# A change to a kernel

A Trainium2 kernel in raw Bass for eight cores. Each change is traced through the code before it is run; then its result is given, and at the end why.

## The inputs

From the reference program:

~~~python
D_MODEL = 2048
BATCH = 8
SEQ = 2048
DEPTH = 1
HEAD_DIM = 128
N_HEADS_SB = 8
N_HEADS_FOX = 8
D_SB = N_HEADS_SB * HEAD_DIM
D_FOX = N_HEADS_FOX * HEAD_DIM
D_FF = -(-8 * D_MODEL // (3 * 256)) * 256
Q_BLOCK = 128
RMS_EPS = 1e-6
SPLIT_SIZES = (D_SB, D_SB, D_SB, D_FOX, D_FOX, D_FOX, N_HEADS_FOX, D_MODEL, D_MODEL)
SPLIT_POINTS = (D_SB, 2 * D_SB, 3 * D_SB,
                3 * D_SB + D_FOX, 3 * D_SB + 2 * D_FOX, 3 * D_SB + 3 * D_FOX,
                3 * D_SB + 3 * D_FOX + N_HEADS_FOX,
                3 * D_SB + 3 * D_FOX + N_HEADS_FOX + D_MODEL)
D_IN = 3 * D_SB + 3 * D_FOX + N_HEADS_FOX + 2 * D_MODEL
kernel_name = "hybrid_stickbreak_forgetting_gated_block"
def setup_inputs(seed: int = 0) -> dict:
    key = jax.random.key(seed)
    ks = jax.random.split(key, 14)
    f32 = jnp.float32
    def dense(k, fan_in, fan_out):
        return jax.random.normal(k, (DEPTH, fan_in, fan_out), f32) * (fan_in ** -0.5)
    def gain(k):
        return 1.0 + 0.02 * jax.random.normal(k, (DEPTH, D_MODEL), f32)
    return {
        "x": jax.random.normal(ks[0], (BATCH, SEQ, D_MODEL), f32),
        "norm_mix_pre": gain(ks[1]),
        "norm_mix_post": gain(ks[2]),
        "w_in": dense(ks[3], D_MODEL, D_IN),
        "b_forget": 3.0 + 0.1 * jax.random.normal(ks[4], (DEPTH, N_HEADS_FOX), f32),
        "w_branch_sb": dense(ks[5], D_SB, D_MODEL),
        "w_branch_fox": dense(ks[6], D_FOX, D_MODEL),
        "w_out": dense(ks[7], D_MODEL, D_MODEL),
        "norm_ffn_pre": gain(ks[8]),
        "norm_ffn_post": gain(ks[9]),
        "w_ffn_gate": dense(ks[10], D_MODEL, D_FF),
        "w_ffn_up": dense(ks[11], D_MODEL, D_FF),
        "w_ffn_down": dense(ks[12], D_FF, D_MODEL),
    }
~~~

## The kernel

This version passes the check below. Parts that the changes do not touch are left out, as marked.

~~~python
import itertools
import numpy as np
import ml_dtypes
from contextlib import ExitStack
import concourse.bass as bass
import concourse.mybir as mybir
from concourse.bass_utils import run_bass_kernel_spmd
F32 = mybir.dt.float32
BF16 = mybir.dt.bfloat16
AF = mybir.ActivationFunctionType
ALU = mybir.AluOpType
D = 2048
S = 2048
NH = 8
DH = 128
DFF = 5632
DIN = 10248
KC = D // 128
FC = DFF // 128
NB = S // 128
NCH = S // 512
EPS = 1e-6
# ... lines 23 to 28 left out
class Res:
    __slots__ = ("name", "w", "rs")
    def __init__(self, name):
        self.name = name
        self.w = None
        self.rs = {}
# ... lines 35 to 39 left out
class Eng:
    def __init__(self, kb, name):
        self.kb = kb
# ... lines 43 to 48 left out
    def wait(self, ev):
        sem, val = ev
        if self.waited.get(sem, 0) >= val:
            return
        self.prog.append(("w", sem, val))
        self.waited[sem] = val
    def tick(self):
        if self.count >= EPOCH:
            self.sem = self.kb.new_sem("e_" + self.name)
            self.own_sems.add(self.sem)
            self.count = 0
        self.count += 1
        return (self.sem, self.count)
    def replay(self, eng):
        for it in self.prog:
            if it[0] == "w":
                eng.wait_ge(it[1], it[2])
            else:
                _, calls, sem, inc = it
# ... lines 68 to 74 left out
class KB:
# ... lines 76 to 84 left out
    def new_sem(self, name):
        self.nsem += 1
        return self.stack.enter_context(self.nc.semaphore(f"{name}_{self.nsem}"))
    def dsem(self, name):
        return DSem(self.new_sem("d_" + name))
    @staticmethod
    def _deps(reads, writes):
        evs = []
        for r in reads:
            if r.w is not None:
                evs.append(r.w)
        for r in writes:
            if r.w is not None:
                evs.append(r.w)
            for s, v in r.rs.items():
                evs.append((s, v))
        return evs
    @staticmethod
    def _commit(ev, reads, writes):
        s, v = ev
        for r in reads:
            if r.rs.get(s, 0) < v:
                r.rs[s] = v
        for r in writes:
            r.w = ev
            r.rs = {}
    def op(self, E, meth, kw, reads=(), writes=()):
        return self.group(E, [(meth, kw)], reads, writes)
    def group(self, E, calls, reads=(), writes=()):
        for ev in self._deps(reads, writes):
            if E is self.pe and ev[0] in E.own_sems:
                continue
            E.wait(ev)
        ev = E.tick()
        E.prog.append(("o", list(calls), ev[0], 1))
        self._commit(ev, reads, writes)
        return ev
    def dma(self, Q, ds, out, in_, reads=(), writes=(), gate=()):
        for r in gate:
            if r.w is not None:
                Q.wait(r.w)
        return self.dma_multi(Q, ds, [(out, in_)], reads, writes)
    def turn(self, Q, ds, out, in_, reads=(), writes=()):
        return self.dma_multi(Q, ds, [(out, in_)], reads, writes, "dma_start_transpose")
    def dma_multi(self, Q, ds, pairs, reads=(), writes=(), meth="dma_start"):
        for ev in self._deps(reads, writes):
            Q.wait(ev)
        Q.prog.append(("o", [(meth, dict(out=o, in_=i)) for o, i in pairs], ds.sem, 16))
        ds.count += 16 * len(pairs)
        ev = (ds.sem, ds.count)
        self._commit(ev, reads, writes)
        return ev
class Alloc:
# ... lines 138 to 147 left out
    def release(self, m):
        keep = []
        for it in self.live:
            (self.dead if it[0] >= m else keep).append(it)
        self.live = keep
        self.top = m
    def kill(self, res):
        keep = []
        for it in self.live:
            (self.dead if it[2] is res else keep).append(it)
        self.live = keep
    def register(self, off, end, res):
        for (o, e, r) in self.dead:
            if o < end and off < e:
                evs = list(r.rs.items())
                if r.w is not None:
                    evs.append(r.w)
                for s_, v in evs:
                    if res.rs.get(s_, 0) < v:
                        res.rs[s_] = v
        self.live.append((off, end, res))
    def alloc(self, name, shape, dtype):
        nbytes = int(np.prod(shape[1:])) * (2 if dtype == BF16 else 4)
        off = (self.top + 63) // 64 * 64
        assert off + nbytes <= self.LIMIT, f"SBUF overflow allocating {name}: {off + nbytes - self.LIMIT} over"
        self.top = off + nbytes
        self.last_off = off
        self.last_end = off + nbytes
        self.n += 1
        return self.nc.alloc_sbuf_tensor_at(f"{name}_{self.n}", shape, dtype, offset=off)
class Filler:
    def __init__(self, items, total):
        self.items = list(items)
        self.n = len(self.items)
        self.total = max(1.0, float(total))
        self.done = 0.0
        self.out = 0
    def tick(self, w=1.0):
        self.done += w
        want = min(self.n, int(self.n * self.done / self.total + 1e-6))
        while self.out < want:
            self.items[self.out]()
            self.out += 1
    def burst(self, k):
        while k > 0 and self.out < self.n:
            self.items[self.out]()
            self.out += 1
            k -= 1
    def flush(self):
        self.burst(self.n)
class Slot:
    def __init__(self, kb, name, shape, dtype, dma=False):
        self.t = kb.al.alloc(name, shape, dtype)
        self.r = Res(name)
        kb.al.register(kb.al.last_off, kb.al.last_end, self.r)
        self.ds = kb.dsem(name) if dma else None
        self.kb = kb
        self.name = name
        self.off = kb.al.last_off
    def view(self, shape, dtype):
        kb = self.kb
        kb.al.n += 1
        return kb.nc.alloc_sbuf_tensor_at(f"{self.name}_v{kb.al.n}", shape, dtype, offset=self.off)
def build_nc(debug=None, upto=99):
    nc = bass.Bass("TRN2", target_bir_lowering=False)
    G = {}
    G["xT"] = nc.dram_tensor("xT", [D, S], F32, kind="ExternalInput").ap()
    G["xq"] = nc.dram_tensor("xq", [NCH, 128, KC, 512], F32, kind="ExternalInput").ap()
    G["wqkv_t"] = nc.dram_tensor("wqkv_t", [48, 128, KC, 128], F32, kind="ExternalInput").ap()
    G["wf_t"] = nc.dram_tensor("wf_t", [128, KC, 8], F32, kind="ExternalInput").ap()
    G["wg_t"] = nc.dram_tensor("wg_t", [32, 128, KC, 128], F32, kind="ExternalInput").ap()
    G["wb_t"] = nc.dram_tensor("wb_t", [KC, 128, 2 * NH, 128], F32, kind="ExternalInput").ap()
    G["wo_t"] = nc.dram_tensor("wo_t", [KC, 128, KC, 128], F32, kind="ExternalInput").ap()
    G["wgu_s"] = nc.dram_tensor("wgu_s", [FC // 2, 2, 128, 4096], F32, kind="ExternalInput").ap()
    G["wfd_t"] = nc.dram_tensor("wfd_t", [KC, 128, FC, 128], F32, kind="ExternalInput").ap()
    G["gains_d"] = nc.dram_tensor("gains", [128, 4 * KC], F32, kind="ExternalInput").ap()
    G["bf_d"] = nc.dram_tensor("bfg", [128, 128], F32, kind="ExternalInput").ap()
    G["cbf_d"] = nc.dram_tensor("cbf", [128, 4 * 128], BF16, kind="ExternalInput").ap()
    G["cf_d"] = nc.dram_tensor("cf32", [128, 2 * 128], F32, kind="ExternalInput").ap()
    G["outT"] = nc.dram_tensor("outT", [D, S], F32, kind="ExternalOutput").ap()
    G["OTs"] = nc.dram_tensor("OTs", [2 * NH, DH, S], BF16).ap()
# ... lines 229 to 234 stand in the diff
    G["dbg"] = None
    if debug is not None:
        G["dbg"] = {k: nc.dram_tensor("dbg_" + k, shp, dt, kind="ExternalOutput").ap()
                    for k, (shp, dt) in debug.items()}
    with ExitStack() as top:
        arena = top.enter_context(nc.sbuf_tensor("arena", [128, 212736], mybir.dt.uint8))
        kb = KB(nc, top)
        kb.al = Alloc(nc)
        banks = []
        pairs = []
        for i in range(4):
            t = top.enter_context(nc.psum_tensor(f"ps{i}", [128, 1024], F32))
            r = (Res(f"ps{2 * i}"), Res(f"ps{2 * i + 1}"))
            pairs.append((t, r))
            banks.append((t[:, 0:512], r[0]))
            banks.append((t[:, 512:1024], r[1]))
        _emit(nc, kb, banks, pairs, G, upto)
        with nc.Block() as block:
            @block.sync
            def _(e):
                kb.sp.replay(e)
            @block.tensor
            def _(e):
                kb.pe.replay(e)
            @block.scalar
            def _(e):
                kb.act.replay(e)
            @block.vector
            def _(e):
                kb.dve.replay(e)
            @block.gpsimd
            def _(e):
                kb.pool.replay(e)
    return nc
def _emit(nc, kb, banks, pairs, G, upto):
    PE, ACT, DVE, POOL, SP = kb.pe, kb.act, kb.dve, kb.pool, kb.sp
    al = kb.al
    xT = G["xT"]
    wqkv_t, wf_t, wg_t, wb_t, wo_t = G["wqkv_t"], G["wf_t"], G["wg_t"], G["wb_t"], G["wo_t"]
    wfd_t = G["wfd_t"]
    gains_d, bf_d, cbf_d, cf_d, outT = G["gains_d"], G["bf_d"], G["cbf_d"], G["cf_d"], G["outT"]
    xq = G["xq"]
    OTs, mixs, hs, ffs, dbg = G["OTs"], G["mixs"], G["hs"], G["ffs"], G["dbg"]
    final_events = []
    cbf = Slot(kb, "cbf", [128, 4 * 128], BF16, dma=True)
# ... lines 280 to 282 left out
    ones_bf = cbf.t[:, 0:128]
    nstrict_bf = cbf.t[:, 128:256]
    nincl_bf = cbf.t[:, 256:384]
    ident_bf = cbf.t[:, 384:512]
    tri_f = cf.t[:, 0:128]
    ones_f = cf.t[:, 128:256]
    TH = 1024
    rstd2 = Slot(kb, "rstd2", [128, TH], F32)
    rstdm = Slot(kb, "rstdm", [128, TH], F32)
    m_u = al.mark()
    uT = Slot(kb, "uT", [128, KC, S], BF16)
    uR = [[Res(f"uT{c}_{j}") for j in range(4)] for c in range(NCH)]
    for r_ in sum(uR, []):
        al.register(uT.off, uT.off + KC * S * 2, r_)
    m_w = al.mark()
    biasT = Slot(kb, "biasT", [128, NCH, NH, NB], F32)
    def finish():
        last = {}
        for sem, val in final_events:
            last[sem] = max(val, last.get(sem, 0))
        for ev in last.items():
            SP.wait(ev)
    def rstd_from_banks(bank_ids, dst_t, dst_r, col0, tmp):
        for i, bi in enumerate(bank_ids):
            bt, br = banks[bi]
            sl = slice(col0 + i * 512, col0 + (i + 1) * 512)
            kb.op(DVE, "tensor_scalar", dict(out=tmp.t[:, 0:512], in0=bt[:, :], scalar1=1.0 / D, scalar2=EPS,
                                             op0=ALU.mult, op1=ALU.add), writes=[br, tmp.r])
            kb.op(ACT, "activation", dict(out=tmp.t[:, 0:512], in_=tmp.t[:, 0:512], func=AF.Ln), writes=[tmp.r])
            kb.op(ACT, "activation", dict(out=dst_t[:, sl], in_=tmp.t[:, 0:512], func=AF.Exp, scale=-0.5),
                  reads=[tmp.r], writes=[dst_r])
# ... lines 314 to 319 left out
    NW = 6
    wbf = [Slot(kb, f"wbf{j}", [128, KC, 128], BF16, dma=True) for j in range(NW)]
    wseq = [(kind, i, j) for i in range(NH) for kind in range(2) for j in (1, 2, 0)]
    ring = banks[2:5]
    pring = banks[0:2]
    bSO = banks[5]
    cnt = {"r": 0, "p": 0, "o": 0, "so": 0, "w": 0}
    def take():
        b_ = ring[cnt["r"] % 3]
        cnt["r"] += 1
        return b_
    def ptake():
        b_ = pring[cnt["p"] % 2]
        cnt["p"] += 1
        return b_
    def load_w(upto_n, after=()):
        while cnt["w"] < min(len(wseq), upto_n):
# ... lines 337 to 339 left out
            dst = wbf[n % NW]
            kb.dma(POOL, dst.ds, dst.t[:, :, :], wqkv_t[kind * 24 + j * 8 + i], writes=[dst.r], gate=after)
    def mk_qkv(par):
        sets = []
        for kind in range(2):
# ... lines 345 to 347 left out
            sets.append((q_, k_, v_))
            for sl in (q_, k_, v_):
                sl.c = [Res(f"{sl.name}c{c}") for c in range(NCH)]
                for r_ in sl.c:
                    al.register(sl.off, sl.off + (NB * 260 if sl is v_ else 2 * S), r_)
            kb.op(POOL, "memset", dict(ap=v_.t[:, :, 128:130], constant=1.0), writes=v_.c)
        return sets
    def rs_of(q):
        sl = (rstdm, rstd2)[q // 2]
        return sl.t[:, (q % 2) * 512:(q % 2) * 512 + 512], sl.r
    def evict(dst_ap, dst_r, bank, tc, kind):
        bt, br_ = bank
        rs, rr = rs_of(tc)
        if kind == 0:
            kb.op(DVE, "scalar_tensor_tensor", dict(out=dst_ap, in0=bt, scalar=SCALE, in1=rs, op0=ALU.mult,
                                                    op1=ALU.mult), reads=[rr], writes=[br_, dst_r])
        elif kind == 1:
            kb.op(DVE, "tensor_tensor", dict(out=dst_ap, in0=bt, in1=rs, op=ALU.mult), reads=[rr], writes=[br_, dst_r])
        else:
            cs = rcol.t[:, 4 * tc:4 * tc + 4].unsqueeze(2).broadcast_to([128, 4, 128])
            kb.op(DVE, "tensor_tensor", dict(out=dst_ap, in0=bt, in1=cs, op=ALU.mult), reads=[rcol.r],
                  writes=[br_, dst_r])
    def proj_tile(n, tc):
        kind, i, j = wseq[n]
        w = wbf[n % NW]
        dst = qkv[i % 2][kind][j]
        st_ = {}
        def half(hf_):
            def f():
                if hf_ == 0:
                    st_["b"] = ptake()
                bt, br_ = st_["b"]
                ks = range(8 * hf_, 8 * hf_ + 8)
                kb.group(PE, [("matmul", dict(out=bt[:, :], lhsT=w.t[:, k, :],
                                              rhs=uT.t[:, k, tc * 512:(tc + 1) * 512],
                                              start=(k == 0), stop=(k == KC - 1))) for k in ks],
                         reads=[w.r] + uR[tc], writes=[br_])
                if hf_ == 1:
                    evict(dst.t[:, tc * 512:(tc + 1) * 512], dst.c[tc], (bt[:, :], br_), tc, j)
            return f
        def vhalf(hf_):
            def f():
                if hf_ == 0:
                    st_["b"] = ptake()
                bt, br_ = st_["b"]
                for a in (2 * hf_, 2 * hf_ + 1):
                    t0 = tc * 512 + a * 128
                    kb.group(PE, [("matmul", dict(out=bt[:, a * 128:(a + 1) * 128], lhsT=uT.t[:, k, t0:t0 + 128],
                                                  rhs=w.t[:, k, :], start=(k == 0), stop=(k == KC - 1)))
                                  for k in range(KC)],
                             reads=[w.r] + uR[tc], writes=[br_])
                if hf_ == 1:
                    evict(dst.t[:, 4 * tc:4 * tc + 4, 0:128], dst.c[tc], (bt.rearrange("p (a b) -> p a b", a=4), br_), tc, j)
# ... lines 401 to 414 left out
    def norm_piece(tc, j):
        bt, br = banks[6 + tc % 2]
# ... lines 417 to 429 left out
        sl = (rstdm, rstd2)[tc // 2]
        rstd_from_banks([6 + tc % 2], sl.t, sl.r, (tc % 2) * 512, tmp1)
    def norm_col(tc):
        rs, rr = rs_of(tc)
        bt, br = banks[4]
# ... lines 435 to 482 left out
    load_w(2, after=[xs[1].r])
    load_w(3, after=[xs[3].r])
    load_w(4, after=[xs[5].r])
    load_w(5, after=[xs[7].r])
# ... lines 487 to 489 left out
        for it in t_:
# ... lines 491 to 506 left out
    for it in seq:
# ... lines 508 to 525 left out
    NKE, NWT = 6, 11
    Wb = [Slot(kb, f"W{i}", [128, 512], BF16) for i in range(4)]
    WT = [Slot(kb, f"WT{i}", [128, 4, 128], BF16, dma=True) for i in range(NWT)]
    be = [Slot(kb, f"be{i}", [128, 512], BF16) for i in range(NKE)]
# ... lines 530 to 538 left out
    for qb in range(NB):
        hi = (qb + 1) * 128
        n = hi
        while hi > 0:
            lo = max(0, hi - 512)
# ... lines 544 to 548 left out
    def sb_A(g, par, qb, n, lo, hi):
        qT, kT, V = qkv[par][0]
        w = hi - lo
        b_, k_, i_, w_, wt = be[g % NKE], ke[g % NKE], In[0], Wb[g % 4], WT[g % NWT]
# ... lines 553 to 558 left out
        kb.group(PE, calls, reads=[qT.c[qb // 4], cbf.r] + kT.c[lo // 512:(hi - 1) // 512 + 1], writes=[zr])
# ... lines 560 to 563 left out
    def sb_S(g, qb, n, lo, hi):
        w = hi - lo
        b_, k_, i_, w_, wt = be[g % NKE], ke[g % NKE], In[0], Wb[g % 4], WT[g % NWT]
# ... lines 567 to 573 left out
    def sb_B(g, hh, par, qb, n, lo, hi):
# ... lines 575 to 578 left out
        nb = (hi - lo) // 128
# ... lines 580 to 593 left out
    def acc(j):
        bt, br_ = banks[6 + j // 2]
# ... lines 596 to 605 left out
        kb.group(PE, calls, reads=[kT.c[b // 4], qT.c[c], cbf.r], writes=[rz])
# ... lines 607 to 620 left out
        kb.group(PE, calls, reads=[V.c[b // 4], p.r], writes=brs)
# ... lines 622 to 647 left out
    def tiles(ns, tcs, then=None):
        out = []
        for n in ns:
            kind, _, j = wseq[n]
# ... lines 652 to 675 left out
    def at(off, name, shape, dtype, dma=False):
        al.top = off
        end = off + int(np.prod(shape[1:])) * (2 if dtype == BF16 else 4)
        for o, e, r in al.live:
            assert not (o < end and off < e), (name, r.name)
        return Slot(kb, name, shape, dtype, dma=dma)
    def gate_tile(w, tc, bi):
        bt, br_ = banks[bi]
        def half(hf_):
            def f():
                kb.group(PE, [("matmul", dict(out=bt[:, :], lhsT=w.t[:, k, :], rhs=uT.t[:, k, tc * 512:(tc + 1) * 512],
                                              start=(k == 0), stop=(k == KC - 1)))
                              for k in range(8 * hf_, 8 * hf_ + 8)], reads=[w.r] + uR[tc], writes=[br_])
            return f
        return [half(0), half(1)]
    def load_A(c):
        for j, src in ((0, wg_t[c]), (1, wg_t[KC + c]), (2, wb_t[c])):
            dst = wg[c % 2][j]
            kb.dma(POOL, dst.ds, dst.t[:, :, :], src, writes=[dst.r])
    wob = G["wob"]
    wob_ds = kb.dsem("wob")
# ... lines 697 to 699 left out
    for i in range(NH):
# ... lines 701 to 704 left out
        fl = Filler(items, 2 * 22)
# ... lines 706 to 752 left out
    for sl in [OT1] + wg[0] + wg[1]:
# ... lines 754 to 758 left out
    NQ = S // 512
    mix_res = [[Res(f"mix{c}_{q}") for q in range(NQ)] for c in range(KC)]
    h_res = [[Res(f"h{c}_{q}") for q in range(NQ)] for c in range(KC)]
    ff_res = [[Res(f"ff{c}_{q}") for q in range(NQ)] for c in range(KC)]
# ... lines 763 to 768 left out
    def at(off_kb, name, shape, dtype, dma=False):
        return at_b(base + int(off_kb * 1024), name, shape, dtype, dma=dma)
    def drop(*slots):
        for s_ in slots:
            al.kill(s_.r)
    stores = {}
    def st2(sl, kind="p"):
        key = sl.name.replace("mh", "fl") if kind == "p" else sl.name
        if (key, kind) not in stores:
            stores[(key, kind)] = kb.dsem("st_" + kind + key)
        return stores[(key, kind)]
    def stat_mm(bi, sq_ap, sq_res, c):
        sb_t, sb_r = banks[bi]
# ... lines 782 to 788 left out
    for rr in mgR:
        for r_ in rr:
            al.register(merged.off, merged.off + KC * TH * 2, r_)
    WO = 156.75
    named = {}
    def sat(off, name, shape, dtype):
        sl = at(off, name, shape, dtype)
        if name not in named:
            named[name] = kb.dsem(name)
        sl.ds = named[name]
# ... lines 799 to 815 left out
    nb = {"a": 0, "w": 0}
    def P5(hf, filler):
        for c in range(KC):
            wgs, wgf, wb = wg[c % 2]
            first = hf == 0 and c == 0
# ... lines 821 to 827 left out
            def gates(tc):
                q = 2 * hf + tc
                tsl = slice(q * 512, (q + 1) * 512)
# ... lines 831 to 834 left out
            def gpost(tc):
                rs, rr = rs_of(2 * hf + tc)
# ... lines 837 to 880 left out
    def load_wo(c):
        dst = wo[nb["w"] % 3]
        nb["w"] += 1
        kb.dma(SP, dst.ds, dst.t[:, :, :], wob[c], reads=[wob_r], writes=[dst.r])
    def WOUT(hf, filler, bset):
        pend = []
# ... lines 887 to 889 left out
        for c in range(KC):
            w = wo[(w0 + c) % 3]
            parts = [range(0, 12), range(12, 16)] if c == 0 else [range(0, 16)]
            bb = [banks[bset[(n + tc) % len(bset)]] for tc in range(2)]
            for ks in parts:
                for tc in range(2):
                    bt, br_ = bb[tc]
# ... lines 897 to 902 left out
            for tc in range(2):
                bt, br_ = bb[tc]
# ... lines 905 to 918 left out
    def hpass_items(hf, sbank0, xh, mh, sqh):
        jobs = [(c, tc) for c in range(KC) for tc in range(2)]
        NJ = len(jobs)
# ... lines 922 to 925 left out
        def load(n):
            if n < NJ:
                c, tc, q, tsl = where(n)
# ... lines 929 to 931 left out
        def make(n):
            c, tc, q, tsl = where(n)
# ... lines 934 to 943 left out
        def stat(n):
            c, tc, q, tsl = where(n)
# ... lines 946 to 948 left out
            def f():
                LA = 2 if len(xh) < 7 else 5
                if n == 0:
                    for x_ in range(LA):
                        load(x_)
                load(n + LA)
                if n < NJ:
                    make(n)
                if 1 <= n <= NJ:
                    square(n - 1)
                if 3 <= n:
                    stat(n - 3)
# ... lines 961 to 965 left out
    FORM_B = {1: 0, 5: 1, 2: 2, 3: 3, 4: 4, 6: 5, 7: 6}
    def u2_items(hf, Ft, FR, hb):
# ... lines 968 to 973 left out
        def mk(k):
            def f():
                if len(hb) > 1:
                    load(k + 1)
                pr = hb[k % len(hb)]
                for i, sl in enumerate(pr):
                    r = k + 8 * i
                    kb.op(DVE, "scalar_tensor_tensor",
                          dict(out=sl.t[:, :], in0=sl.t[:, :], scalar=gains.t[:, 2 * KC + r:2 * KC + r + 1],
                               in1=rstd2.t[:, :], op0=ALU.mult, op1=ALU.mult),
                          reads=[gains.r, rstd2.r], writes=[sl.r])
                B11, B12 = pr[0].t[:, 0:512], pr[0].t[:, 512:1024]
                B21, B22 = pr[1].t[:, 0:512], pr[1].t[:, 512:1024]
                rr = [pr[0].r, pr[1].r]
                for p, a_, b_, op in ((1, B11, B22, ALU.add), (5, B22, None, None), (2, B11, None, None),
                                      (3, B12, B22, ALU.subtract), (4, B21, B11, ALU.subtract),
                                      (6, B11, B12, ALU.add), (7, B21, B22, ALU.add)):
                    dst = Ft.t[:, FORM_B[p], k, :]
                    if b_ is None:
                        kb.op(ACT, "activation", dict(out=dst, in_=a_, func=AF.Copy), reads=rr, writes=[FR[FORM_B[p]]])
                    else:
                        kb.op(DVE, "tensor_tensor", dict(out=dst, in0=a_, in1=b_, op=op), reads=rr,
                              writes=[FR[FORM_B[p]]])
                if len(hb) == 1:
                    load(k + 1)
            return f
# ... lines 1000 to 1003 left out
        for i, r_ in enumerate(FR):
            al.register(Ft.off + 8192 * i, Ft.off + 8192 * (i + 1), r_)
        return Ft, FR
    nofill = Filler([], 1)
    N0 = 12
    FORM_A = {1: (0, 3, ALU.add), 5: (0, 1, ALU.add), 2: (2, 3, ALU.add), 3: (0, None, None), 4: (3, None, None),
# ... lines 1010 to 1018 left out
    def pre_make(j):
        for x, p in enumerate(PORD):
            a_, b_, op = FORM_A[p]
            dst = pf[(7 * j + x) % 6]
# ... lines 1023 to 1032 left out
    fl = Filler([(lambda j: (lambda: pre_make(j // 2) if j % 2 == 1 else None))(j) for j in range(2 * N0)], 2 * N0)
# ... lines 1034 to 1046 left out
    xh = [sat(WO + 2 * i, f"xh{i}", [128, 512], F32) for i in range(4)]
# ... lines 1048 to 1051 left out
    fl = Filler(hp0[:-1], 30)
# ... lines 1053 to 1062 left out
    for r_ in sum(uR, []):
# ... lines 1064 to 1068 left out
    F = [mkF(0, "F0"), None]
# ... lines 1070 to 1072 left out
    dring_ds = [kb.dsem(f"formd{i}") for i in range(8)]
    def mk_dring():
        out = [at(92 + 2 * i, f"formd{i}", [128, 8, 128], BF16) for i in range(8)]
        for sl, ds in zip(out, dring_ds):
# ... lines 1077 to 1086 left out
    for si, seg in enumerate(segs):
# ... lines 1088 to 1109 left out
    def load_stage(s_, now):
        m, i, hs_ = sets[s_]
        sl = stage[slot_of[s_]]
        kb.dma(SP, sl.ds, sl.t[:, :, :].rearrange("p a b -> p (a b)"), wgu_s[i, m], writes=[sl.r])
        ready[s_] = now + (4 if len(hs_) == 2 else 7)
    def produce(now, most):
        while npr[1] < len(prodD):
            s_, p = prodD[npr[1]]
            if not freeD or use_at[(s_, p)] > now + 16 or (s_ > nS[0] and now < dring_from[0]):
                break
            npr[1] += 1
            j = freeD.pop(0)
            dst = dring[j]
            held[(s_, p)] = (dst, j)
            kb.dma(SP, dst.ds, dst.t[:, :, :].rearrange("p a b -> p (a b)"), fd[sets[s_][1], PORD.index(p)],
                   reads=[fd_res[sets[s_][1]][PORD.index(p)]], writes=[dst.r])
        k_ = 0
        while npr[0] < len(prodS):
# ... lines 1128 to 1132 left out
            j = freeS.pop(0)
            sl, dst = stage[slot_of[s_]], formw[j]
            held[(s_, p)] = (dst, j)
            a_, b_, op = FORM_A[p]
            o = dst.t[:, :, :].rearrange("p a b -> p (a b)")
            if b_ is None:
                kb.op(ACT, "activation", dict(out=o, in_=sl.t[:, a_, :], func=AF.Copy), reads=[sl.r], writes=[dst.r])
            else:
                k_ += 1
                kb.op(DVE, "tensor_tensor", dict(out=o, in0=sl.t[:, a_, :], in1=sl.t[:, b_, :], op=op),
                      reads=[sl.r], writes=[dst.r])
            if p == PORD[-1]:
                if s_ == nS[1] - 1:
                    drop(stage[1])
# ... lines 1147 to 1154 left out
    fl = Filler(u2_items(0, F[0][0], F[0][1], hb) + pre_items, KC - 1)
    WOUT(1, fl, [0, 1, 2, 3])
    fl.flush()
    al.kill(merged.r)
    for rr in mgR:
        for r_ in rr:
            al.kill(r_)
    drop(*wo, *hb[0], *hb[1], *mixst, *sqm, tmpB)
    sg = [at(164 + 2 * i, f"sg{i}", [128, 512], F32) for i in range(4)] + [None] * 4
    hb1 = [[at(172 + 4 * j, f"hbx{j}", [128, TH], F32, dma=True) for j in range(2)]]
    snap = [[at(180 + 6 * h + 2 * j, f"sn{h}_{j}", [128, 512], F32) for j in range(3)] for h in range(2)]
    aout = [at(192 + i, f"ao{i}", [128, 512], BF16, dma=True) for i in range(4)]
    xh = [sat(108 + 2 * i, f"xh{i}", [128, 512], F32) for i in range(7)]
# ... lines 1168 to 1171 left out
    def evict_gu(s_, p, h):
        m, i, hs_ = sets[s_]
        par = (s_ % 2) if len(hs_) == 1 else h
        bi = par
        P, R, X = banks[0 + bi], banks[2 + bi], banks[4 + (h if len(hs_) == 2 else 0)]
        sn = snap[par]
        if p in (5, 2, 1):
            src = {5: P, 2: R, 1: X}[p]
            dst = sn[{1: 0, 2: 1, 5: 2}[p]]
            kb.op(ACT, "activation", dict(out=dst.t[:, :], in_=src[0][:, :], func=AF.Copy), writes=[src[1], dst.r])
            if p == 1:
                for j in (1, 2):
                    kb.op(POOL, "tensor_tensor", dict(out=sn[0].t[:, :], in0=sn[0].t[:, :], in1=sn[j].t[:, :],
# ... lines 1185 to 1189 left out
        if m == 0:
            if p in (3, 4):
                kb.op(ACT, "activation", dict(out=g.t[:, :], in_=src[0][:, :], func=AF.Silu), writes=[src[1], g.r])
            else:
                kb.op(DVE, "tensor_tensor", dict(out=g.t[:, :], in0=src[0][:, :], in1=sn[0].t[:, :], op=ALU.add),
# ... lines 1195 to 1199 left out
        if p in (3, 4):
            kb.op(DVE, "tensor_tensor", dict(out=ao.t[:, :], in0=src[0][:, :], in1=g.t[:, :], op=ALU.mult),
                  reads=[g.r], writes=[src[1], ao.r])
        else:
            tp = sn[2 if p == 6 else 1]
            kb.op(DVE, "tensor_tensor", dict(out=tp.t[:, :], in0=src[0][:, :], in1=sn[0].t[:, :], op=ALU.add),
                  reads=[sn[0].r], writes=[src[1], tp.r])
            kb.op(DVE, "tensor_tensor", dict(out=ao.t[:, :], in0=tp.t[:, :], in1=g.t[:, :], op=ALU.mult),
# ... lines 1208 to 1210 left out
        kb.dma(SP, ao.ds, ad[f, :, q * 512:(q + 1) * 512], ao.t[:, :], reads=[ao.r], writes=[a_res[f][q]])
    def gu_step(n):
        s_, p = steps[n]
        m, i, hs_ = sets[s_]
        w, j = held.pop((s_, p))
        for h in hs_:
            par = (s_ % 2) if len(hs_) == 1 else h
            P, R, X = banks[0 + par], banks[2 + par], banks[4 + (h if len(hs_) == 2 else 0)]
            bt, br_ = {5: P, 3: P, 6: P, 2: R, 4: R, 7: R, 1: X}[p]
            Ft, FR = F[h]
            fi = FORM_B[p]
            kb.group(PE, [("matmul", dict(out=bt[:, :], lhsT=w.t[:, k, :], rhs=Ft.t[:, fi, k, :],
                                          start=(p in (5, 2, 1) and k == 0), stop=(k == 7),
                                          skip_group_check=(p in (3, 4, 6, 7)))) for k in range(8)],
                     reads=[w.r, FR[fi]], writes=[br_])
            evict_gu(s_, p, h)
        (freeD if is_d[s_] else freeS).append(j)
        if n == seg_end[0] - 1:
            drop(*dring)
# ... lines 1230 to 1232 left out
    hp1 = hpass_items(1, 6, xh, mh, sqh)
    nA = seg_end[0]
    fl = Filler(hp1, int(nA * 0.55))
    fl2 = None
    for n in range(nA):
        gu_step(n)
        if fl.out < fl.n:
            fl.tick()
        else:
            if fl2 is None:
                drop(*xh, *mh, *sqh, tmpH[0])
                F[1] = mkF(108, "F1")
                fl2 = Filler(u2_items(1, F[1][0], F[1][1], hb1), nA - n - 6)
            fl2.tick()
    fl2.flush()
    drop(*hb1[0])
    for i in range(4):
        sg[4 + i] = at(172 + 2 * i, f"sg{4 + i}", [128, 512], F32)
    for n in range(seg_end[0], seg_end[1]):
        gu_step(n)
    al.kill(F[0][0].r)
    for r_ in F[0][1]:
        al.kill(r_)
    wd = [at(11 * i, f"wd{i}", [128, FC, 128], BF16, dma=True) for i in range(2)]
    NSL = 17
    F1_ORDER = (5, 2, 1, 3, 4, 6, 7)
    a_off = [22 + 8 * i for i in range(4)] + [108 + 8 * FORM_B[p] for p in F1_ORDER] + [56 + 8 * i for i in range(6)]
# ... lines 1260 to 1268 stand in the diff
               reads=[a_res[4 * gi + i][2 * hf + j] for i in range(4) for j in range(2)], writes=[sl.r])
    for n in range(seg_end[1], seg_end[2]):
# ... lines 1271 to 1277 stand in the diff
        if j == 0:
            al.kill(F[1][0].r)
        if s_ == len(sets) - 1:
            al.kill(F[1][1][FORM_B[p]])
            i = 4 + F1_ORDER.index(p)
            mk_as(i)
            load_a(0, i)
    drop(stage[0], *dring, *formw, *sg, *snap[0], *snap[1], *aout)
    for i in range(11, NSL):
        mk_as(i)
    wd.append(at(164, "wd2", [128, FC, 128], BF16, dma=True))
    ffst = [at(175 + 2 * i, f"ffst{i}", [128, 512], F32, dma=True) for i in range(2)]
# ... lines 1290 to 1347 stand in the diff
                                          rhs=sl.t[:, j, tc * 512 + lo:tc * 512 + lo + w],
# ... lines 1349 to 1469 stand in the diff
    s = np.arange(128)[None, :]
    cb = np.concatenate([
        np.ones((128, 128)),
        np.where(s >= j, NEG, 0.0),
        np.where(j > s, NEG, 0.0),
        np.eye(128),
    ], axis=1).astype(ml_dtypes.bfloat16)
    cfm = np.concatenate([(j <= s).astype(np.float32), np.ones((128, 128), np.float32)], axis=1)
    return np.ascontiguousarray(cb), np.ascontiguousarray(cfm)
def make_in_maps(inputs, cores):
    cb, cfm = _consts()
    g = np.stack([np.asarray(inputs[k], np.float32)[0] for k in
                  ("norm_mix_pre", "norm_mix_post", "norm_ffn_pre", "norm_ffn_post")])
    gains = np.ascontiguousarray(g.reshape(4, KC, 128).transpose(2, 0, 1).reshape(128, 4 * KC))
    bfg = np.ascontiguousarray(np.broadcast_to(
        np.tile(np.asarray(inputs["b_forget"], np.float32)[0], NB)[None, :], (128, 128)))
    def tiles(w):
        w = np.asarray(w, np.float32)
        K_, N_ = w.shape
        return np.ascontiguousarray(w.reshape(K_ // 128, 128, N_ // 128, 128).transpose(2, 1, 0, 3))
    def quads(w):
        K_, N_ = w.shape
        t = w.reshape(2, K_ // 256, 128, N_ // 256, 2, 128).transpose(3, 2, 4, 0, 1, 5)
        return np.ascontiguousarray(t).reshape(N_ // 256, 128, -1)
    w_in = np.asarray(inputs["w_in"], np.float32)[0]
    wb = np.concatenate([tiles(np.asarray(inputs["w_branch_sb"], np.float32)[0]),
                         tiles(np.asarray(inputs["w_branch_fox"], np.float32)[0])], axis=2)
    shared = {
# ... lines 1498 to 1504 left out
        "wfd_t": tiles(np.asarray(inputs["w_ffn_down"], np.float32)[0]),
        "gains": gains, "bfg": bfg, "cbf": cb, "cf32": cfm,
# ... lines 1507 to 1509 left out
    for b in cores:
# ... lines 1511 to 1513 left out
        maps.append(m)
    return maps
def kernel(**inputs):
# ... lines 1517 to 1519 left out
    out = np.stack([np.ascontiguousarray(np.asarray(r["outT"], np.float32).T) for r in res.results])
    return out
~~~

## The check

Each version is built for the chip and then run in the instruction-level simulator with its race detector on. The run must end, and the outputs must be finite and agree with the reference within bounds. A version can fail by a data race, a semaphore race, a deadlock, NaN or inf, wrong values, a read of memory that it has not written, or a refusal by the build. The simulator fills memory that was never written with NaN and refuses most reads of bytes that still belong to an earlier tile.

## Change 1, to the kernel above

~~~diff
--- before.py
+++ after.py
@@ -229,6 +229,7 @@
     G["mixs"] = nc.dram_tensor("mixs", [D, S], F32).ap()
     G["hs"] = nc.dram_tensor("hs", [D, S], F32).ap()
     G["wob"] = nc.dram_tensor("wob", [KC, 128, KC, 128], BF16).ap()
+    G["wdb"] = nc.dram_tensor("wdb", [KC, 128, FC, 128], BF16).ap()
     G["fd"] = nc.dram_tensor("fd", [12, 7, 128, 1024], BF16).ap()
     G["ad"] = nc.dram_tensor("ad", [FC, 128, S], BF16).ap()
     G["ffs"] = nc.dram_tensor("ffs", [D, S], F32).ap()
@@ -1260,9 +1261,17 @@
     asl = [at(a_off[i], f"as{i}", [128, 4, TH], BF16, dma=True) for i in range(4)] + [None] * (NSL - 4)
     def mk_as(i):
         asl[i] = at(a_off[i], f"as{i}", [128, 4, TH], BF16, dma=True)
-    def load_wd(n, c):
-        dst = wd[n % 3]
-        kb.dma(POOL, dst.ds, dst.t[:, :, :], wfd_t[c], writes=[dst.r])
+    dseq = [(c, (0, 1)) for c in range(KC)] + [(c, (2,)) for c in range(KC)] + [(c, (3,)) for c in range(KC)]
+    wdb = G["wdb"]
+    wdb_r = [Res(f"wdb{c}") for c in range(KC)]
+    def load_wd(n):
+        if n < KC:
+            kb.dma(POOL, wd[n % 3].ds, wd[n % 3].t[:, :, :], wfd_t[n], writes=[wd[n % 3].r])
+        elif n < len(dseq):
+            kb.dma(ACT, st2(wd[n % 3], "l"), wd[n % 3].t[:, :, :], wdb[dseq[n][0]], reads=[wdb_r[dseq[n][0]]],
+                   writes=[wd[n % 3].r])
+    def keep_wd(n):
+        kb.dma(ACT, st2(wd[n % 3], "s"), wdb[n], wd[n % 3].t[:, :, :], reads=[wd[n % 3].r], writes=[wdb_r[n]])
     def load_a(hf, gi):
         sl = asl[(11 * hf + gi) % NSL]
         kb.dma(SP, sl.ds, sl.t[:, :, :], ad[4 * gi:4 * gi + 4, :, hf * TH:(hf + 1) * TH].rearrange("f p t -> p f t"),
@@ -1271,7 +1280,7 @@
         gu_step(n)
         j = n - seg_end[1]
         if j in (40, 64):
-            load_wd(j // 64, j // 64)
+            load_wd(j // 64)
         if j in (88, 104, 120, 136):
             load_a(0, (j - 88) // 16)
         s_, p = steps[n]
@@ -1290,58 +1299,43 @@
     sqf = [at(179 + i, f"sqf{i}", [128, 512], BF16) for i in range(2)]
     fll = [at(181 + 2 * i, f"fl{i}", [128, 512], F32, dma=True) for i in range(5)]
     hll = [at(104 + 2 * i if i < 2 else 187 + 2 * i, f"hl{i}", [128, 512], F32, dma=True) for i in range(5)]
-    rstd3 = rstdm
-    load_wd(2, 2)
+    tmpD = at(54, "tmpD", [128, 512], F32)
+    load_wd(2)
     for gi in range(0, 6):
         load_a(1, gi)
-    def final_items(jobs, tail):
+    def final_items(jobs):
         NJ = len(jobs)
         LA = len(hll) - 1
-        n0, h0 = nb["f"], nb["h"]
-        nb["h"] += NJ
-        if not tail or jobs[0][1] == 2:
-            nb["f"] += NJ
+        n0 = nb["f"]
+        nb["f"] += NJ
         def load(n):
             if n < NJ:
-                c, q, lo, w = jobs[n]
-                tsl = slice(q * 512 + lo, q * 512 + lo + w)
-                hh_ = hll[(h0 + n) % len(hll)]
-                kb.dma(SP, hh_.ds, hh_.t[:, 0:w], hs[c * 128:(c + 1) * 128, tsl], reads=[h_res[c][q]], writes=[hh_.r])
-                if q < 3:
-                    ff_ = fll[(n0 + n) % len(fll)]
-                    kb.dma(SP, ff_.ds, ff_.t[:, 0:w], ffs[c * 128:(c + 1) * 128, tsl], reads=[ff_res[c][q]],
-                           writes=[ff_.r])
+                c, q = jobs[n]
+                tsl = slice(q * 512, (q + 1) * 512)
+                hh_, ff_ = hll[(n0 + n) % len(hll)], fll[(n0 + n) % len(fll)]
+                kb.dma(SP, hh_.ds, hh_.t[:, :], hs[c * 128:(c + 1) * 128, tsl], reads=[h_res[c][q]], writes=[hh_.r])
+                kb.dma(SP, ff_.ds, ff_.t[:, :], ffs[c * 128:(c + 1) * 128, tsl], reads=[ff_res[c][q]], writes=[ff_.r])
         def start():
             for n in range(LA):
                 load(n)
         def mk(n):
             def f():
-                c, q, lo, w = jobs[n]
-                tsl = slice(q * 512 + lo, q * 512 + lo + w)
-                hh_ = hll[(h0 + n) % len(hll)]
-                if q < 3:
-                    ff_ = fll[(n0 + n) % len(fll)]
-                    ft, fr = ff_.t[:, 0:w], ff_.r
-                else:
-                    ft, fr = ffb.t[:, c, lo:lo + w], ffR[c][lo // 256]
-                col = (q % 2) * 512 + lo
-                kb.op(DVE, "tensor_tensor", dict(out=ft, in0=ft, in1=rstd3.t[:, col:col + w], op=ALU.mult),
-                      reads=[rstd3.r], writes=[fr])
-                kb.op(DVE if tail else POOL, "tensor_tensor", dict(out=ft, in0=ft, in1=hh_.t[:, 0:w], op=ALU.add),
-                      reads=[hh_.r], writes=[fr])
-                if not tail:
-                    ev = kb.dma(POOL, st2(ff_), outT[c * 128:(c + 1) * 128, tsl], ft, reads=[fr])
-                elif q < 3:
-                    ev = kb.dma(ACT, st2(ff_, "a"), outT[c * 128:(c + 1) * 128, tsl], ft, reads=[fr])
-                else:
-                    ev = kb.dma(ACT, st_out, outT[c * 128:(c + 1) * 128, tsl], ft, reads=[fr])
-                final_events.append(ev)
+                c, q = jobs[n]
+                hh_, ff_ = hll[(n0 + n) % len(hll)], fll[(n0 + n) % len(fll)]
+                rs = rstdm.t[:, q * 512:q * 512 + 512] if q < 2 else rstd2.t[:, 0:512]
+                kb.op(DVE, "tensor_tensor", dict(out=ff_.t[:, :], in0=ff_.t[:, :], in1=rs, op=ALU.mult),
+                      reads=[(rstdm if q < 2 else rstd2).r], writes=[ff_.r])
+                kb.op(POOL, "tensor_tensor", dict(out=ff_.t[:, :], in0=ff_.t[:, :], in1=hh_.t[:, :], op=ALU.add),
+                      reads=[hh_.r], writes=[ff_.r])
+                final_events.append(kb.dma(POOL, st2(ff_), outT[c * 128:(c + 1) * 128, q * 512:(q + 1) * 512],
+                                           ff_.t[:, :], reads=[ff_.r]))
                 load(n + LA)
             return f
-        return start, [mk(n) for n in range(NJ)]
-    st_out = kb.dsem("st_out")
-    nb.update(f=0, h=0, d=0, m=0)
-    def down_mm(hf, wdc, bt, br_, tc, gis, lo=0, w=512):
+        return [start] + [mk(n) for n in range(NJ)]
+    nb.update(f=0, d=0, m=0)
+    hold_c = KC - 3
+    def down_mm(n, bt, br_, q, gis, lo=0, w=512):
+        wdc, hf, tc = wd[n % 3], q // 2, q % 2
         for gi in gis:
             sl = asl[(11 * hf + gi) % NSL]
             kb.group(PE, [("matmul", dict(out=bt[:, 0:w], lhsT=wdc.t[:, 4 * gi + j, :],
@@ -1349,121 +1343,132 @@
                                           start=(gi + j == 0), stop=(gi == 10 and j == 3))) for j in range(4)],
                      reads=[wdc.r, sl.r], writes=[br_])
     pend = []
-    def stat_w(bi, sf, c, lo, w):
+    def stat_w(bi, sf, lo, w, first, last):
         sb_t, sb_r = banks[bi]
-        first, last = (hold_c if w < 512 else 0), (hold_c - 1 if bi == 7 and hold_c < KC and w == 512 else KC - 1)
-        kb.op(PE, "matmul", dict(out=sb_t[:, lo:lo + w], lhsT=ones_bf, rhs=sf.t[:, 0:w], start=(c == first),
-                                 stop=(c == last)), reads=[sf.r, cbf.r], writes=[sb_r])
-    def down_ev(hf, c, tc, bt, br_, lo=0, w=512):
+        kb.op(PE, "matmul", dict(out=sb_t[:, lo:lo + w], lhsT=ones_bf, rhs=sf.t[:, 0:w], start=first, stop=last),
+              reads=[sf.r, cbf.r], writes=[sb_r])
+    def down_ev(c, q, bt, br_, lo=0, w=512):
         fs, sf = ffst[nb["m"] % 2], sqf[nb["m"] % 2]
         nb["m"] += 1
-        q = 2 * hf + tc
         kw = dict(in_=bt[:, 0:w], func=AF.Copy, scale=gains.t[:, 3 * KC + c:3 * KC + c + 1])
         if q == 3:
             kb.op(ACT, "activation", dict(out=ffb.t[:, c, lo:lo + w], **kw), reads=[gains.r],
                   writes=[br_] + ffR[c][lo // 256:(lo + w) // 256])
         else:
             kb.op(ACT, "activation", dict(out=fs.t[:, :], **kw), reads=[gains.r], writes=[br_, fs.r])
+        kb.op(ACT, "activation", dict(out=sf.t[:, 0:w], in_=bt[:, 0:w], func=AF.Square), writes=[br_, sf.r])
+        if q < 3:
             kb.dma(ACT, fs.ds, ffs[c * 128:(c + 1) * 128, q * 512:(q + 1) * 512], fs.t[:, :],
                    reads=[fs.r], writes=[ff_res[c][q]])
-        kb.op(ACT, "activation", dict(out=sf.t[:, 0:w], in_=bt[:, 0:w], func=AF.Square), writes=[br_, sf.r])
         if pend:
             stat_w(*pend.pop(0))
-        pend.append((6 + tc if w == 512 else 6 - lo // 256, sf, c, lo, w))
-    def bank():
-        b_ = banks[nb["d"] % 6]
+        if w < 512:
+            pend.append((6 - lo // 256, sf, lo, w, c == hold_c, c == KC - 1))
+        else:
+            pend.append((6 + q % 2, sf, 0, 512, c == 0, c == (hold_c - 1 if q == 3 else KC - 1)))
+    def bank(m=6):
+        b_ = banks[nb["d"] % m]
         nb["d"] += 1
         return b_
+    def rstd_part(lo):
+        bt, br = banks[7]
+        b2, r2 = banks[6 - lo // 256]
+        tm = tmpD.t[:, 0:256]
+        kb.op(DVE, "tensor_scalar", dict(out=tm, in0=bt[:, lo:lo + 256], scalar1=1.0 / D, scalar2=EPS,
+                                         op0=ALU.mult, op1=ALU.add), writes=[br, tmpD.r])
+        kb.op(DVE, "scalar_tensor_tensor", dict(out=tm, in0=b2[:, lo:lo + 256], scalar=1.0 / D, in1=tm, op0=ALU.mult,
+                                                op1=ALU.add), writes=[r2, tmpD.r])
+        kb.op(ACT, "activation", dict(out=tm, in_=tm, func=AF.Ln), writes=[tmpD.r])
+        kb.op(ACT, "activation", dict(out=rstd2.t[:, 512 + lo:768 + lo], in_=tm, func=AF.Exp, scale=-0.5),
+              reads=[tmpD.r], writes=[rq3[lo // 256]])
+    rq3 = [Res("rq3a"), Res("rq3b")]
+    st_out = kb.dsem("st_out")
+    hg = []
+    def load_hg(gs):
+        for g_ in gs:
+            off = (156, 108, 181, 189)[g_]
+            sl = at(off, f"hg{g_}", [128, 4, 512], F32)
+            sl.ds = named[f"xh{g_}"]
+            hg.append(sl)
+            kb.dma(SP, sl.ds, sl.t[:, :, :], hs[512 * g_:512 * g_ + 512, 1536:2048].rearrange("(a p) t -> p a t", p=128),
+                   reads=[h_res[c_][3] for c_ in range(4 * g_, 4 * g_ + 4)], writes=[sl.r])
+    def tail_items(lo):
+        def mk(g_):
+            def f():
+                cs = slice(4 * g_, 4 * g_ + 4)
+                ft = ffb.t[:, cs, lo:lo + 256]
+                rr = [ffR[c_][lo // 256] for c_ in range(4 * g_, 4 * g_ + 4)]
+                rs = rstd2.t[:, 512 + lo:768 + lo].unsqueeze(1).broadcast_to([128, 4, 256])
+                kb.op(DVE, "tensor_tensor", dict(out=ft, in0=ft, in1=rs, op=ALU.mult), reads=[rq3[lo // 256]], writes=rr)
+                kb.op(DVE, "tensor_tensor", dict(out=ft, in0=ft, in1=hg[g_].t[:, :, lo:lo + 256], op=ALU.add),
+                      reads=[hg[g_].r], writes=rr)
+                final_events.append(kb.dma(ACT, st_out, outT[512 * g_:512 * g_ + 512, 1536 + lo:1792 + lo]
+                                           .rearrange("(a p) t -> p a t", p=128), ft, reads=rr))
+            return f
+        return [mk(g_) for g_ in range(4)]
     ALLG = range(11)
-    for hf in range(2):
-        early = {0: 4, 1: 6}[hf]
-        hold_c = KC - 3 if hf == 1 else KC
-        if hf == 1:
-            fin_s, fin_i = final_items([(c, tc, 0, 512) for c in range(KC) for tc in range(2)], False)
-            fl = Filler(fin_i, 11)
-            fin_s()
-        else:
-            fl = nofill
-        for c in range(hold_c):
-            n = KC * hf + c
-            wdc = wd[n % 3]
-            if c < 2:
-                if c == 0:
-                    bb = [[bank(), bank()] for _ in range(2)]
-                    for c2 in range(2):
-                        for tc in range(2):
-                            down_mm(hf, wd[(n + c2) % 3], *bb[c2][tc], tc, range(0, early))
-                for tc in range(2):
-                    down_mm(hf, wdc, *bb[c][tc], tc, range(early, 11))
-                    down_ev(hf, c, tc, *bb[c][tc])
+    fl = nofill
+    bb = {}
+    for n, (c, qs) in enumerate(dseq):
+        if n == 2 * KC + hold_c:
+            break
+        early = {0: 4, KC: 6}.get(n - c, 0)
+        if c == 0 and early:
+            for c2 in range(2):
+                for q in qs:
+                    bb[(c2, q)] = bank()
+                    down_mm(n + c2, *bb[(c2, q)], q, range(0, early))
+        for q in qs:
+            if (c, q) in bb:
+                b_ = bb.pop((c, q))
+                down_mm(n, *b_, q, range(early, 11))
             else:
-                b2 = [bank(), bank()]
-                for tc in range(2):
-                    down_mm(hf, wdc, *b2[tc], tc, ALLG)
-                    down_ev(hf, c, tc, *b2[tc])
-            if n + 3 < 2 * KC:
-                load_wd(n + 3, (n + 3) % KC)
-            fl.tick()
-        if hf == 0:
-            for gi in range(6, 11):
-                load_a(1, gi)
+                b_ = bank()
+                down_mm(n, *b_, q, ALLG)
+            if n == KC - 1 and q == 1:
+                for gi in range(6, 11):
+                    load_a(1, gi)
+            down_ev(c, q, *b_)
+            if q == 0:
+                keep_wd(n)
+        load_wd(n + 3)
+        fl.tick()
+        if n == KC:
             drop(*asl[5:11])
             ffb = at(124, "ffb", [128, KC, 512], F32)
-            ffR = [[Res(f"ffb{c}_{j}") for j in range(2)] for c in range(KC)]
-            for r_ in sum(ffR, []):
-                al.register(ffb.off, ffb.off + KC * 2048, r_)
-            while pend:
+            ffR = [[Res(f"ffb{c_}_{j}") for j in range(2)] for c_ in range(KC)]
+            for c_ in range(KC):
+                for j in range(2):
+                    al.register(ffb.off + 2048 * c_, ffb.off + 2048 * (c_ + 1), ffR[c_][j])
+            rstd_from_banks([6, 7], rstdm.t, rstdm.r, 0, tmpD)
+            fl = Filler(final_items([(c_, q) for c_ in range(KC) for q in range(2)]), 19.5)
+        if n == 2 * KC:
+            rstd_from_banks([6], rstd2.t, rstd2.r, 0, tmpD)
+        if n == 2 * KC + 4:
+            fl.flush()
+            fl = Filler(final_items([(c_, 2) for c_ in range(KC)]), hold_c - 6)
+        if n == 2 * KC + 2:
+            load_hg((0, 1))
+    fl.flush()
+    drop(*fll, *hll[2:])
+    load_hg((2, 3))
+    for lo in (0, 256):
+        for c in range(hold_c, KC):
+            b_ = bank(5)
+            down_mm(2 * KC + c, *b_, 3, ALLG, lo, 256)
+            if lo == 256 and c == hold_c:
                 stat_w(*pend.pop(0))
-            rstd_from_banks([6, 7], rstd3.t, rstd3.r, 0, rstd2)
-    fl.flush()
-    fll += [at(156 + 2 * i, f"flx{i}", [128, 512], F32, dma=True) for i in range(4)]
-    hll += [at(108 + 2 * i, f"hlx{i}", [128, 512], F32, dma=True) for i in range(4)]
-    f0, i0 = final_items([(c_, 2, 0, 512) for c_ in range(KC)], True)
-    f0()
-    subs = [(0, 0, 512), (1, 0, 256), (1, 256, 256)]
-    work = []
-    def step(k):
-        while k > 0 and work:
-            work.pop(0)()
-            k -= 1
-    def rstd_part(bi, lo, w, col):
-        bt, br = banks[bi]
-        kb.op(DVE, "tensor_scalar", dict(out=rstd2.t[:, 0:w], in0=bt[:, lo:lo + w], scalar1=1.0 / D, scalar2=EPS,
-                                         op0=ALU.mult, op1=ALU.add), writes=[br, rstd2.r])
-        if w < 512:
-            b2, r2 = banks[6 - lo // 256]
-            kb.op(DVE, "scalar_tensor_tensor", dict(out=rstd2.t[:, 0:w], in0=b2[:, lo:lo + w], scalar=1.0 / D,
-                                                    in1=rstd2.t[:, 0:w], op0=ALU.mult, op1=ALU.add),
-                  writes=[r2, rstd2.r])
-        kb.op(ACT, "activation", dict(out=rstd2.t[:, 0:w], in_=rstd2.t[:, 0:w], func=AF.Ln), writes=[rstd2.r])
-        kb.op(ACT, "activation", dict(out=rstd3.t[:, col:col + w], in_=rstd2.t[:, 0:w], func=AF.Exp, scale=-0.5),
-              reads=[rstd2.r], writes=[rstd3.r])
-    for si, (tc, lo, w) in enumerate(subs):
-        for c in range(hold_c, KC):
-            b_ = banks[nb["d"] % 5]
-            nb["d"] += 1
-            down_mm(1, wd[(KC + c) % 3], b_[0], b_[1], tc, ALLG, lo, w)
-            if si > 0 and c == hold_c:
-                while pend:
-                    stat_w(*pend.pop(0))
-                rstd_part(6 + subs[si - 1][0], subs[si - 1][1], subs[si - 1][2], (512 * (si - 1), 512)[si - 1 > 0])
-                if si == 1:
-                    work += i0
-                else:
-                    f1, i1 = final_items([(c_, 3, 0, 256) for c_ in range(KC)], True)
-                    work += [f1] + i1
-                    step(1)
-            down_ev(1, c, tc, *b_, lo, w)
-            if si > 0:
-                step(5 if si == 1 else 4)
-    step(99)
+                rstd_part(0)
+                tail = tail_items(0)
+            down_ev(c, 3, *b_, lo, 256)
+            if lo == 256:
+                tail.pop(0)()
+    tail[0]()
     while pend:
         stat_w(*pend.pop(0))
-    rstd_part(7, 256, 256, 768)
-    f1, i1 = final_items([(c_, 3, 256, 256) for c_ in range(KC)], True)
-    f1()
-    work += i1
-    step(99)
+    rstd_part(256)
+    for it in tail_items(256):
+        it()
     finish()
 def _consts():
     j = np.arange(128)[:, None]
~~~

### Trace

1. Hunks in order.
- Build: DRAM `wdb` [16,128,44,128] BF16 is added.
- `load_wd(n)` walks the 48-entry `dseq`. Below 16 it loads by POOL from `wfd_t`, above by ACT from `wdb`, on new semaphores `st2(..,"l")`. `keep_wd` stores on `"s"`.
- The call in the gate/up loop becomes `load_wd(j // 64)`.
- `tmpD` is placed at 54 KB. `final_items` is full-width only, with `start` as its first item.
- `down_mm`, `stat_w`, `down_ev`, `bank` and `rstd_part` change signatures.
- New: `rq3`, `load_hg` (four 8 KB slots), `tail_items`, and one loop over `dseq` plus a two-half tail for q=3.

2. Weight slots. j=40 gives `load_wd(0)` and j=64 gives `load_wd(1)`; `load_wd(2)` follows the append of `wd2`. The loop issues `load_wd(n + 3)` at the end of trip n, so the last full trip, n=44, loads entry 47. The tail uses `down_mm(2 * KC + c, ...)` with c=13..15, entries 45, 46, 47 in slots 0, 1, 2. Each was loaded at n=42, 43, 44. The slots agree.

3. Can a reload overwrite a slot that the store or PE still reads? `keep_wd(n)` commits a read of `wd[n%3].r` under "s". `load_wd(n+3)` lists that Res in `writes`, so `_deps` returns the store's event and the PE events. At n=0, POOL waits for both before entry 3.

4. Is `wdb[c]` written before its read? Entry 16 is loaded at n=13 from `wdb[0]`, stored at n=0; entry 31 at n=28 from `wdb[15]`, stored at n=15. `reads=[wdb_r[dseq[n][0]]]` waits on the store's full semaphore count. This matters because the Trainium skill's DMA page says placing two DMAs on one queue does not order a read after a write; the wait does. Both sides are BF16 with shape [128,44,128], so no cast is asked of ACT's queue.

5. Can two increments in flight meet one wait on "l" or "s"? The next "l" load on a slot waits for the matmuls that waited for the previous one. The next "s" store waits for a slot load that waited for the previous store. One DMA per semaphore is in flight.

6. Early groups. `{0: 4, KC: 6}.get(n - c, 0)` gives 4 for n=0..15, 6 for 16..31, 0 afterwards. At n=0 banks 0..3 take gi 0..3 for c=0,1 and q=0,1; the pops at n=0 and 1 finish gi 4..10. At n=2, banks 4 and 5 take `ALLG`. At n=16, `nb["d"]`=32, so banks 2 and 3 take gi 0..5 of entries 16 and 17, both loaded by n=14. Each contraction runs gi 0 to 10 once.

7. Activations for the second half. `load_a(1, 6..10)` goes to slots 17%17=0 to 4, emitted after the last q=1 matmul at n=15; the slots' PE reads are waited on by SP. At n=16, `drop(*asl[5:11])` frees slots whose hf=0 readers are all emitted; hf=1 uses 11..16 and 0..4. Nothing live is dropped.

8. Statistics banks. `down_ev` pops one pending stat per call. At n=16 it pops (15,q=1) with `last`, so banks 6 and 7 are complete when `rstd_from_banks([6, 7])` is emitted; q=2's first stat starts bank 6 at n=17. At n=32 the pop is (15,q=2), then bank 6 is read. Bank 7 restarts for q=3 at n=33.

9. Would start bits clear a live sum in the tail? The q=3 sum over c=0..12 sits in bank 7; half 0 restarts bank 6 (q=2 already read) and half 256 takes bank 5. The 512-wide group closes at c=12 through `hold_c - 1`. Tail outputs come from `bank(5)`: d=61..66 give 1,2,3,4,0,1, away from 5..7. `rstd_part` pairs `bt[:, lo:lo+256]` with `banks[6 - lo // 256]`, matching `stat_w`'s columns. Each VectorE op has a single PSUM input.

10. Tail order. After half 0, pend holds c=15; at lo=256, c=13 it is popped, then `rstd_part(0)` runs. `down_ev` then finds pend empty and appends. Three items are popped over c=13..15, and `tail[0]()` runs the fourth. The final `while pend` drains c=15 before `rstd_part(256)`.

11. Space in KB from base. `tmpD` is 54–56: slots 0..3 end at 54 and the 56.. slots follow. `ffb` is 124–156. Slot 6 was at 108, slot 10 at 156, slot 4 stays at 116–124. Thus hg0 at 156–164 and hg1 at 108–116 are free after the drop; hll0/1 end at 108. hg2 181–189 and hg3 189–197 cover `fll` and `hll[2:]`, dropped first. `register` carries their store and read events.

12. `ffR` and `rq3` histories. Each `ffR[c][j]` registers the 2 KB row, inheriting the reads of old slots. `rq3` starts empty although `rstd2` columns 512..1023 were read by the u2 items on DVE. Is the ACT write ordered after them? Those DVE ops fed F1, PE read F1 before these matmuls, and ACT waits on the matmuls. The chain orders it.

13. `hg` reuses `named["xh0..3"]`, shared with earlier loads on SP. Could an old increment be pending? hg0's region waits on PE reads of slot 10, after F0 and F1, which together needed every h tile; hence the old xh loads were consumed. The hg2/3 loads come later on SP. The `h_res` reads cover all four rows of each group.

14. `final_items`. First filler: 33 items over 19.5, ticks n=17..36, flushed at 36. Second: 17 items over 7, ticks from 37, flushed after the loop. `load(n + 4)` takes the slot of job n-1, with the store waited on through `rs`. The q=2 scale is `rstd2[:,0:512]`, written at n=32. Output columns 0..1535 come from here, and 1536+lo to 1792+lo from `tail_items`. `st_out` is shared, but only its total is waited on, by `finish`.

15. Deadlock? ACT's `load_wd` waits on matmuls whose evictions ACT already awaited and on old stores. SP's `load_hg((2, 3))` waits on POOL stores already emitted. Every wait points to earlier-emitted work.

16. No fault is found. The riskiest new access is the read-back of `wdb` through ACT, closed by `reads=[wdb_r[dseq[n][0]]]`; next is the `rq3` half of `rstd2`, closed by the chain in step 12. The forecast is that the version passes.

Verdict before the run: it passes the check (chance of passing: 90 in 100).

### Result

The version passed the check. It also gave the right result on a Trainium2 chip.

## Why change 1 passed

A near version failed with a semaphore race:

~~~text
SemaphoreRace: SP (I-4000) increments semaphore 228:d_fl0_129 from 112 to 128 and is not ordered after DVE (I-40521)'s wait for it >= 112, which can be met by SP (I-3991) (incremented it to 112) and also by this update: on hardware the wait may pass after either.
~~~

From that version to this one:

~~~diff
--- before.py
+++ after.py
@@ -1389,5 +1389,5 @@
             off = (156, 108, 181, 189)[g_]
             sl = at(off, f"hg{g_}", [128, 4, 512], F32)
-            sl.ds = (fll if g_ < 2 else hll)[g_ % 2].ds
+            sl.ds = named[f"xh{g_}"]
             hg.append(sl)
             kb.dma(SP, sl.ds, sl.t[:, :, :], hs[512 * g_:512 * g_ + 512, 1536:2048].rearrange("(a p) t -> p a t", p=128),
~~~

The place most likely to break is the early `load_hg((0, 1))` at n=34, issued while `final_items` is still streaming. After 18 filler ticks, int(33·18/19.5)=30 of 33 items are out: the start and jobs 0 to 28. Every load is already emitted, but jobs 29 to 31 still have to wait.

`fl0` takes jobs 0, 5, 10, 15, 20, 25 and 30, seven loads, so its semaphore reaches 112. In the near version `sl.ds = (fll if g_ < 2 else hll)[g_ % 2].ds` gave `hg0` that same semaphore, taking it to 128. `hg0` sits at 156, outside `fll`, so `load_hg` has no reason to wait for job 30's load or for its DVE multiply. That matches the message: by these counts I-3991 is job 30's load, I-4000 `hg0`'s, and I-40521 the multiply's wait.

`sl.ds = named[f"xh{g_}"]` instead uses semaphores from the earlier h pass, whose tiles had to be consumed before F1, hence before the matmuls that the `hg0` and `hg1` loads wait on; the lines consuming `xh` are left out.

The message states the deciding rule: a wait must not be reachable by a later increment that is ordered neither after the wait nor after the increments that the wait counted. The Trainium skill's DMA page likewise asks for one semaphore per in-flight slot. The near version on a chip: not run.

The trace in hindsight. The forecast was right. Step 13 decided it: it asked whether an old increment could be pending on `named["xh0..3"]` and closed it through F1 and the PE reads of slot 10. Recounted, step 12 is inexact: it says that the u2 ops on DVE fed F1, but those of the first half, `u2_items(0, F[0][0], F[0][1], hb)`, fed F0. PE read F0 too in `gu_step` before these matmuls, so the order it concludes still holds. Step 13's "the old xh loads were consumed" rests partly on left-out lines of `hpass_items`. Step 14 had the filler counts but did not note that at n=34 three jobs are still to be emitted. The result settles, for this build, the doubts over the reused `xh` semaphores and the empty `rq3` history.

To carry over. When a load is issued early into a new slot but borrows an existing DMA semaphore, count that semaphore's loads and check that the new load is ordered after every wait on its last value, or after the loads which that wait counts; freedom of the bytes does not show this.
